# A change to a kernel

A Trainium2 kernel in Tile for eight cores. Each change is traced through the code before it is run; then its result is given, and at the end why.

## The inputs

From the reference program:

~~~python
D_MODEL = 1024
BATCH = 1
SEQ = 512
DEPTH = 2
GRID_W = 64
CTX_LEN = 256
N_MIXERS = 2
N_HEADS = 8
KV_HEADS = 2
GROUP = N_HEADS // KV_HEADS
HEAD_DIM = D_MODEL // N_HEADS
Q_DIM = N_HEADS * HEAD_DIM
KV_DIM = KV_HEADS * HEAD_DIM
AXIS_DIM = HEAD_DIM // 2
AXIS_PAIRS = AXIS_DIM // 2
ROPE_THETA = 10000.0
Q_BLOCK = 128
ATTN_SCALE = 1.0 / math.sqrt(HEAD_DIM)
POOL_WINDOWS = (2, 4, 8, 16)
POOL_GROUPS = len(POOL_WINDOWS)
POOL_CH = D_MODEL // POOL_GROUPS
D_FF = 2816
CONV_W = 3
N_MOD = 6
EPS = 1e-6
kernel_name = "hybrid_attn_pool_convffn_diffusion_trunk"
_drawn_inputs = setup_float32
def setup_float32(seed: int = 0) -> dict:
    key = jax.random.key(0)
    ks = jax.random.split(key, 32)
    f32 = jnp.float32
    n_attn = (DEPTH + N_MIXERS - 1) // N_MIXERS
    n_pool = DEPTH // N_MIXERS
    nrm = lambda k, shape, s: jax.random.normal(k, shape, f32) * s
    gain = lambda k, shape: 1.0 + 0.05 * jax.random.normal(k, shape, f32)
    return {
        "x": nrm(ks[0], (BATCH, SEQ, D_MODEL), 1.0),
        "c": nrm(ks[1], (BATCH, D_MODEL), 1.0),
        "ctx": nrm(ks[2], (BATCH, CTX_LEN, D_MODEL), 1.0),
        "c_ctx": nrm(ks[3], (D_MODEL,), 1.0),
        "w_mod": nrm(ks[4], (DEPTH, D_MODEL, N_MOD * D_MODEL), 0.5 * D_MODEL ** -0.5),
        "b_mod": nrm(ks[5], (DEPTH, N_MOD * D_MODEL), 0.02),
        "g_pre_mix": gain(ks[6], (DEPTH, D_MODEL)),
        "g_post_mix": gain(ks[7], (DEPTH, D_MODEL)),
        "g_pre_ffn": gain(ks[8], (DEPTH, D_MODEL)),
        "g_post_ffn": gain(ks[9], (DEPTH, D_MODEL)),
        "w_qkv": nrm(ks[10], (n_attn, D_MODEL, Q_DIM + 2 * KV_DIM), D_MODEL ** -0.5),
        "g_q": gain(ks[11], (n_attn, HEAD_DIM)),
        "g_k": gain(ks[12], (n_attn, HEAD_DIM)),
        "w_o": nrm(ks[13], (n_attn, Q_DIM, D_MODEL), Q_DIM ** -0.5),
        "w_pool": nrm(ks[14], (n_pool, POOL_GROUPS, POOL_CH, POOL_CH), POOL_CH ** -0.5),
        "b_pool": nrm(ks[15], (n_pool, POOL_GROUPS, POOL_CH), 0.02),
        "pool_scale": gain(ks[16], (n_pool, D_MODEL)),
        "w_up": nrm(ks[17], (DEPTH, D_MODEL, 2 * D_FF), D_MODEL ** -0.5),
        "conv_w": nrm(ks[18], (DEPTH, CONV_W, D_FF), CONV_W ** -0.5),
        "conv_b": nrm(ks[19], (DEPTH, D_FF), 0.02),
        "w_down": nrm(ks[20], (DEPTH, D_FF, D_MODEL), D_FF ** -0.5),
    }
def setup_float32(seed=0):
    import zlib
    import numpy as np
    out = dict(_drawn_inputs(seed))
    spreads = {}
    factors = {'g_pre_mix': 3.556,
     'g_post_mix': 2.795,
     'g_post_ffn': 2.804,
     'g_q': 8.0,
     'g_k': 8.0,
     'b_pool': 8.0,
     'pool_scale': 4.211,
     'conv_b': 8.0}
    for name, (base, spread) in spreads.items():
        noise = np.random.default_rng([zlib.crc32(name.encode()), seed]).standard_normal(out[name].shape)
        drawn = base * np.exp(spread * noise) if base else spread * noise
        out[name] = __import__('jax').numpy.asarray(drawn.astype(out[name].dtype))
    for name, factor in factors.items():
        out[name] = (out[name] * factor).astype(out[name].dtype)
    return out
def setup_inputs():
    return {k: jnp.asarray(v).astype(jnp.bfloat16) for k, v in setup_float32(0).items()}
~~~

## The kernel

This version passes the check below.

~~~python
import math
import ml_dtypes
import numpy as np
import concourse.bass as bass
from concourse import mybir
from concourse.libnrt import get_dma_mask_from_physical, logical_to_physical_core_id
A = mybir.ActivationFunctionType
O = mybir.AluOpType
X = mybir.AxisListType
BF = mybir.dt.bfloat16
F16 = mybir.dt.float16
F32 = mybir.dt.float32
ALL = ("core_a", "core_b", "hbm")
RG = [list(range(8))]
EPS = 1e-6
SCALE = 1.0 / math.sqrt(128.0)
INFLIGHT = 4
WARM_A, WARM_B, WARM_C = 6, 5, 3
FFM = [(0, 128), (128, 128), (256, 96)]
def input_shard_spec():
    return {
        "x": (None, ALL, None),
        "ctx": (None, ALL, None),
        "c": (None, ALL),
        "c_ctx": (ALL,),
        "w_mod": (None, ALL, None),
        "conv_w": (None, None, ALL),
        "conv_b": (None, ALL),
    }
def _tables():
    inv = 10000.0 ** (-np.arange(32, dtype=np.float64) / 32)
    t = np.arange(512)
    ang = np.stack([(t // 64)[:, None] * inv, (t % 64)[:, None] * inv], axis=1)
    cos, sin = np.cos(ang), np.sin(ang)
    C = np.stack([cos, cos], axis=2).reshape(512, 128)
    S = np.stack([-sin, sin], axis=2).reshape(512, 128)
    rope = np.zeros((8, 128, 2, 96), np.float32)
    rope[:, :, 0, 64:] = 1.0
    for r in range(8):
        rope[r, :, 0, :64] = C[r * 64:(r + 1) * 64].T
        rope[r, :, 1, :64] = S[r * 64:(r + 1) * 64].T
    own = np.zeros((8, 128, 2, 4, 64), np.float32)
    halo = np.zeros((8, 128, 4, 64), np.float32)
    for r in range(8):
        for g, w in enumerate((2, 4, 8, 16)):
            for u in range(64):
                tt = r * 64 + u
                lo, hi = max(0, tt - w // 2), min(512, tt + w - w // 2)
                for s in range(lo, hi):
                    v = 1.0 / (hi - lo) - (1.0 if s == tt else 0.0)
                    rs, us = s // 64, s % 64
                    if rs == r:
                        own[r, us, 0, g, u] = v
                        own[r, 64 + us, 1, g, u] = v
                    elif us < 8:
                        halo[r, rs * 8 + us, g, u] = v
                    else:
                        halo[r, 64 + rs * 8 + us - 56, g, u] = v
    band = np.concatenate([own.reshape(8, 128, 512), halo.reshape(8, 128, 256)], axis=2)
    return rope, band.astype(np.float16)
def _consts16():
    ident = np.eye(128)
    perm = np.zeros((128, 128))
    for d in range(128):
        perm[d ^ 32, d] = 1.0
    p = np.arange(128)
    comb = (p[:, None] % 64 == p[None, :] % 64) / 1024.0
    combc = (p[:, None] % 32 == p[None, :] % 32) / 1024.0
    return np.concatenate([ident, perm, comb, combc], axis=1).astype(np.float16)
def kernel(tc, ins, outs):
    nc = tc.nc
    out = outs[0]
    V, S, G, T, SP = nc.vector, nc.scalar, nc.gpsimd, nc.tensor, nc.sync
    rope_np, band_np = _tables()
    rope_d = nc.inline_tensor(rope_np, name="rope_tab")
    band_d = nc.inline_tensor(band_np, name="band_tab")
    c16_d = nc.inline_tensor(_consts16(), name="c16_tab")
    pid = SP.partition_id()
    SYNC = mybir.DependencyInfo(mybir.DependencyClass.Sync, mybir.DependencyReason.DATA)
    with (
        tc.sbuf_pool(name="sb", bufs=1) as sb,
        tc.sbuf_pool(name="wk", bufs=1) as wk,
        tc.psum_pool(name="pp", bufs=1) as pp,
        tc.manual_schedule(),
    ):
        def bank(name):
            return pp.tile([128, 512], F32, name=name, tag="b", bufs=8)
        recent = []
        gates = []
        def gate(i):
            gates.append(i)
        def wload(dst, src):
            i = SP.dma_start(out=dst, in_=src)
            if len(recent) >= INFLIGHT:
                tc.add_manual_dep(i.ins, recent[-INFLIGHT].ins.name, SYNC, reason="bounded prefetch")
            while gates:
                tc.add_manual_dep(i.ins, gates.pop().ins.name, SYNC, reason="after the exchange")
            recent.append(i)
        cc = sb.tile([128, 2], BF, name="cc")
        S.dma_start(out=cc[:, 0:1], in_=ins["c"].rearrange("o p -> p o"))
        S.preload_act_table_set("natural_log_exp_and_others")
        eps = sb.tile([128, 1], F32, name="eps")
        V.memset(eps[:], EPS)
        zero = sb.tile([128, 1], F32, name="zero")
        V.memset(zero[:], 0.0)
        onesb = sb.tile([128, 128], BF, name="onesb")
        V.memset(onesb[:], 1.0)
        mean = sb.tile([128, 128], BF, name="mean")
        V.memset(mean[:], 1.0 / 128)
        warm = sb.tile([128, 512], BF, name="warm")
        V.memset(warm[:], 0.0)
        def warmup(n, b=None):
            b = bank("pw") if b is None else b
            for _ in range(n):
                T.matmul(b[:], warm[:, 0:128], warm[:], start=True, stop=True)
        xf = sb.tile([128, 512], BF, name="xf")
        cf = sb.tile([64, 512], BF, name="cf")
        wm0 = sb.tile([128, 6144], BF, name="wm0", tag="wm")
        c16 = sb.tile([128, 4, 128], F16, name="c16")
        SP.dma_start(out=cc[:, 1:2], in_=ins["c_ctx"][:].unsqueeze(1))
        wload(wm0[:, 0:1024], ins["w_mod"][0, :, 0:1024])
        wload(wm0[:, 1024:2048], ins["w_mod"][0, :, 1024:2048])
        S.dma_start(out=xf[0:64, :], in_=ins["x"][0, :, 0:512])
        SP.dma_start(out=xf[64:128, :], in_=ins["x"][0, :, 512:1024])
        S.dma_start(out=c16[:], in_=c16_d[:, :].rearrange("p (k f) -> p k f", k=4))
        SP.dma_start(out=cf[0:32, :], in_=ins["ctx"][0, :, 0:512])
        S.dma_start(out=cf[32:64, :], in_=ins["ctx"][0, :, 512:1024])
        pa = sb.tile([114, 128], BF, name="pa")
        pb = sb.tile([56, 128], BF, name="pb")
        cv = sb.tile([8, 352], BF, name="cv")
        brow = sb.tile([1, 1024], BF, name="brow")
        G.dma_start(out=pa[0:96, :], in_=ins["b_mod"].rearrange("l (k p) -> (l k) p", p=128))
        G.dma_start(out=pa[96:112, :], in_=ins["g_pre_mix"].rearrange("l (k p) -> (l k) p", p=128))
        G.dma_start(out=pa[112:113, :], in_=ins["g_q"][:, :])
        G.dma_start(out=pa[113:114, :], in_=ins["g_k"][:, :])
        wkv = sb.tile([128, 8, 512], BF, name="wkv", tag="wkv")
        wq = [sb.tile([128, 8, 512], BF, name=f"wq{hq}", tag=f"wdn10{hq}") for hq in range(2)]
        wq_r = ins["w_qkv"][0].rearrange("(j p) n -> p j n", p=128)
        def load_qkv():
            for q in range(1, 4):
                wload(wkv[:, 2 * q:2 * q + 2, :], wq_r[:, 2 * q:2 * q + 2, 1024:1536])
            SP.dma_start(out=rope[:], in_=rope_d[bass.ds(pid, 1)].rearrange("o p c t -> (o p) c t"))
            load_q(0, range(4))
            load_q(1, range(3))
        def load_q(hq, qs):
            for q in qs:
                wload(wq[hq][:, 2 * q:2 * q + 2, :], wq_r[:, 2 * q:2 * q + 2, hq * 512:(hq + 1) * 512])
        def load_q1():
            load_q(1, range(3, 4))
        def load_mod0():
            for q in range(4):
                wload(wm0[:, 2048 + q * 1024:3072 + q * 1024], ins["w_mod"][0, :, 2048 + q * 1024:3072 + q * 1024])
        wload(wkv[:, 0:2, :], wq_r[:, 0:2, 1024:1536])
        rope = sb.tile([128, 2, 96], F32, name="rope")
        band = sb.tile([128, 768], F16, name="band")
        wo = sb.tile([128, 8, 1024], BF, name="wo", tag="bigB")
        wup = [None] * 2
        wdn = [[None] * 3 for l in range(2)]
        wm1 = sb.tile([128, 6144], BF, name="wm1", tag="wm")
        wpl = sb.tile([128, 4, 2, 256], BF, name="wpl")
        def load_wo():
            wo_r = ins["w_o"][0].rearrange("(j p) n -> p j n", p=128)
            for q in range(8):
                wload(wo[:, q, :], wo_r[:, q, :])
        def load_pool():
            for g in range(0, 4, 2):
                wload(wpl[:, g:g + 2], ins["w_pool"][0, g:g + 2].rearrange("g (k p) e -> p g k e", p=128))
            SP.dma_start(out=band[:], in_=band_d[bass.ds(pid, 1)].rearrange("o p f -> (o p) f"))
        def load_mod1(qs):
            for q in qs:
                wload(wm1[:, q * 1024:(q + 1) * 1024], ins["w_mod"][1, :, q * 1024:(q + 1) * 1024])
        def load_up(l, parts=range(4)):
            wup[l] = wup[l] or sb.tile([128, 8, 2, 352], BF, name=f"wup{l}", tag="wup")
            r = ins["w_up"][l].rearrange("(j p) n -> p j n", p=128)
            for part in parts:
                q, hv = part // 2, part % 2
                wload(wup[l][:, 4 * q:4 * q + 4, hv, :], r[:, 4 * q:4 * q + 4, bass.ds(pid * 352 + hv * 2816, 352)])
        def load_dn(l, m, qs=range(8)):
            r = ins["w_down"][l].rearrange("(r k) n -> k r n", k=352)
            o, n = FFM[m]
            tag = f"wdn{l}{m}" if l == 0 else ("bigA", "bigB", "wdn00")[m]
            if wdn[l][m]:
                t = None
            elif tag == "bigA":
                t = [sb.tile([128, 4, 1024], BF, name=f"wdn{l}{m}{i}", tag=f"wdn10{i}") for i in range(2)]
            else:
                w = sb.tile([128, 8, 1024], BF, name=f"wdn{l}{m}", tag=tag)
                t = [w[:, 0:4, :], w[:, 4:8, :]]
            wdn[l][m] = wdn[l][m] or t
            t = wdn[l][m]
            for q in qs:
                wload(t[q // 4][0:n, q % 4, :], r[o:o + n, q, :])
        ident, perm = c16[:, 0, :], c16[:, 1, :]
        cmb = sb.tile([128, 2, 128], F32, name="cmb")
        comb, combc = cmb[:, 0, :], cmb[:, 1, :]
        def rstd(dst, ms, bias=eps):
            n = dst.shape[0]
            S.activation(dst, ms, A.Ln, bias=bias[0:n, :])
            S.activation(dst, dst, A.Exp, scale=-0.5, bias=zero[0:n, :])
        def rstd_sqrt(dst, ms, bias=eps):
            S.activation(dst, ms, A.Sqrt, bias=bias[0:dst.shape[0], :])
            V.reciprocal(dst, dst)
        nothing = lambda *a: None
        def gather(dst, src, pattern):
            with tc.collective(replica_groups=RG, shared_outs=[dst], sems=1) as col:
                (recv,) = col.sems
                inc = col.remote_dma_broadcast_einops(dst, src, remote_sem=recv, repeat=pattern)
                col.wait_inc(recv, inc, acquire=[dst])
        pw = bank("pw")
        warmup(8, pw)
        sc = sb.tile([128, 2], F16, name="sc")
        e1 = sb.tile([128, 2], F32, name="e1")
        S.activation(e1[:], cc[:], A.Exp, scale=-1.0)
        V.tensor_scalar(e1[:], e1[:], 1.0, None, O.add)
        V.reciprocal(e1[:], e1[:])
        V.tensor_tensor(sc[:], e1[:], cc[:], O.mult)
        pm = bank("pm")
        for kj in range(16):
            T.matmul(pm[:, kj * 2:kj * 2 + 2], wm0[:, kj * 128:(kj + 1) * 128], sc[:], start=True, stop=True)
        mp = sb.tile([128, 32], F32, name="mp")
        gate(V.tensor_copy(mp[:], pm[:, 0:32]))
        load_qkv()
        ma = sb.tile([128, 8, 32], F32, name="ma")
        gather(ma[:], mp[:], "R p f -> S p R f")
        for i, n in enumerate(("g_post_mix", "g_pre_ffn", "g_post_ffn")):
            G.dma_start(out=pb[i * 16:(i + 1) * 16, :], in_=ins[n].rearrange("l (k p) -> (l k) p", p=128))
        G.dma_start(out=pb[48:56, :], in_=ins["pool_scale"].rearrange("l (k p) -> (l k) p", p=128))
        G.dma_start(out=cv[0:6, :], in_=ins["conv_w"].rearrange("l j f -> (l j) f"))
        G.dma_start(out=cv[6:8, :], in_=ins["conv_b"][:, :])
        G.dma_start(out=brow[:], in_=ins["b_pool"].rearrange("l g e -> l (g e)"))
        junkA = wk.tile([128, 512], BF, name="junkA")
        junkV = wk.tile([128, 512], BF, name="junkV")
        V.tensor_copy(cmb[:], c16[:, 2:4, :])
        r0 = sb.tile([128, 1], F32, name="r0")
        rc = sb.tile([64, 1], F32, name="rc")
        s2 = sb.tile([128, 1], F32, name="s2")
        sy = sb.tile([128, 1], F32, name="sy")
        ssc = sb.tile([64, 1], F32, name="ssc")
        ptp = bank("ptp")
        T.matmul(ptp[:, 0:114], pa[:], ident[0:114, 0:114], start=True, stop=True)
        S.activation(junkA[:], xf[:], A.Square, accum_out=sy[:])
        S.activation(junkA[0:64, :], cf[:], A.Square, accum_out=ssc[:])
        pst, pstc = bank("pst"), bank("pstc")
        T.matmul(pst[:, 0:1], comb, sy[:], start=True, stop=True)
        T.matmul(pstc[0:64, 0:1], combc[0:64, 0:64], ssc[:], start=True, stop=True)
        pcol = sb.tile([128, 114], F32, name="pcol")
        V.tensor_copy(pcol[:], ptp[:, 0:114])
        rstd(r0[:], pst[:, 0:1])
        bmod = pcol[:, 0:96].rearrange("p (l k j) -> p l k j", l=2, k=6)
        gpre = pcol[:, 96:112].rearrange("p (l j) -> p l j", l=2)
        m1 = sb.tile([128, 2, 8, 2], F32, name="m1")
        V.tensor_reduce(m1[:].rearrange("p k j v -> p (k j v)"), ma[:].rearrange("p r f -> p f r"), X.X, O.add)
        V.tensor_tensor(m1[:], m1[:], bmod[:, 0, 0:2, :].unsqueeze(3).to_broadcast([128, 2, 8, 2]), O.add)
        Gm = sb.tile([128, 2, 8], F32, name="Gm")
        V.scalar_tensor_tensor(Gm[:].rearrange("p v j -> p j v"), m1[:, 1, :, :], 1.0,
                               gpre[:, 0, :].unsqueeze(2).to_broadcast([128, 8, 2]), O.add, O.mult)
        def diag_of(r, n, name):
            d = wk.tile([128, 128], F16, name=name, tag=name)
            V.tensor_scalar(d[0:n, 0:n], ident[0:n, 0:n], r, None, O.mult)
            return d
        def transposed(b, src, n, d):
            for i in range(4):
                T.matmul(b[:, i * n:(i + 1) * n], src[0:n, i * 128:(i + 1) * 128], d[0:n, 0:n], start=True, stop=True)
        dx = diag_of(r0[:], 128, "dx")
        rstd(rc[:], pstc[0:64, 0:1])
        dc = diag_of(rc[:], 64, "dc")
        bx, bc = bank("bx"), bank("bc")
        transposed(bx, xf, 128, dx)
        transposed(bc, cf, 64, dc)
        warmup(WARM_A, pw)
        hT = sb.tile([128, 8, 96], F16, name="hT")
        t1 = wk.tile([128, 512], F32, name="t1", tag="t1")
        t2 = wk.tile([128, 512], F32, name="t2", tag="t2")
        for v, b, nt, o, t in ((0, bx, 64, 0, t1), (1, bc, 32, 64, t2)):
            n = 4 * nt * 2
            tv = t[:, 0:n].rearrange("p (h i t) -> p h i t", h=2, i=4)
            gb = Gm[:, v, :].rearrange("p (h i) -> p h i", h=2).unsqueeze(3).to_broadcast([128, 2, 4, nt])
            V.tensor_tensor(tv, b[:, 0:n].rearrange("p (i h t) -> p h i t", i=4, h=2), gb, O.mult)
            V.tensor_tensor(hT[:, :, o:o + nt], t[:, 0:n].rearrange("p (j t) -> p j t", j=8),
                            m1[:, 0, :, v].unsqueeze(2).to_broadcast([128, 8, nt]), O.add)
        nsx0 = sb.tile([128, 1], F32, name="nsx0")
        V.tensor_scalar(nsx0[:], pst[:, 0:1], -1.0, None, O.mult)
        bex0 = sb.tile([128, 1], F32, name="bex0")
        V.tensor_scalar(bex0[:], pst[:, 0:1], EPS, None, O.add)
        gq, gk = pcol[:, 112:113], pcol[:, 113:114]
        kown = sb.tile([128, 2, 96], F16, name="kown")
        vown = sb.tile([96, 256], BF, name="vown")
        kall = sb.tile([128, 8, 2, 96], F16, name="kall")
        vall = sb.tile([96, 8, 256], BF, name="vall")
        pk, pv_ = bank("pk"), bank("pv")
        for g in range(2):
            for j in range(8):
                T.matmul(pk[:, g * 96:(g + 1) * 96], wkv[:, j, g * 128:(g + 1) * 128], hT[:, j, :],
                         start=(j == 0), stop=(j == 7))
        sqk = wk.tile([128, 192], BF, name="sqk")
        S.activation(sqk[:], pk[:, 0:192], A.Square)
        rawk = wk.tile([128, 192], F16, name="rawk")
        V.tensor_scalar(rawk[:], pk[:, 0:192], gk, None, O.mult)
        psq = [bank("psq0"), bank("psq1")]
        def q_mm(heads):
            for h in heads:
                for j in range(8):
                    T.matmul(psq[h // 4][:, h % 4 * 64:h % 4 * 64 + 64], wq[h // 4][:, j, h % 4 * 128:h % 4 * 128 + 128],
                             hT[:, j, 0:64], start=(j == 0), stop=(j == 7))
        pkp, pko = bank("pkp"), bank("pko")
        def v_mm(js):
            for j in js:
                T.matmul(pv_[0:96, 0:256], hT[:, j, :], wkv[:, j, 256:512], start=(j == 0), stop=(j == 7))
        v_mm(range(4))
        T.matmul(pko[:, 0:192], mean[:], sqk[:], start=True, stop=True)
        v_mm(range(4, 6))
        T.matmul(pkp[:, 0:192], perm, rawk[:], start=True, stop=True)
        v_mm(range(6, 8))
        q_mm(range(4))
        rsk = wk.tile([128, 192], F32, name="rsk")
        rstd(rsk[:], pko[:, 0:192])
        def rope_mul(t, src, which, nh, tt):
            V.tensor_tensor(t[:, 0:nh * tt].rearrange("p (h t) -> p h t", h=nh), src.rearrange("p (h t) -> p h t", h=nh),
                            rope[:, which, 0:tt].unsqueeze(1).to_broadcast([128, nh, tt]), O.mult)
        rope_mul(t1, rawk[:], 0, 2, 96)
        rope_mul(t2, pkp[:, 0:192], 1, 2, 96)
        V.tensor_tensor(t1[:, 0:192], t1[:, 0:192], t2[:, 0:192], O.add)
        gqs = sb.tile([128, 1], F32, name="gqs")
        gate(V.tensor_tensor(kown[:].rearrange("p g t -> p (g t)"), t1[:, 0:192], rsk[:], O.mult))
        gather(kall[:], kown[:], "R p g t -> S p R g t")
        load_q1()
        load_mod0()
        load_wo()
        load_up(0)
        load_dn(0, 0, range(6))
        V.tensor_scalar(gqs[:], gq, SCALE, None, O.mult)
        q16 = [sb.tile([128, 4, 64], F16, name=f"q16{i}") for i in range(2)]
        rq = [sb.tile([128, 2], F32, name=f"rq{i}") for i in range(2)]
        nrq = [sb.tile([128, 2], F32, name=f"nrq{i}") for i in range(2)]
        raws, pqps, sqqs = {}, {}, {}
        def q_perm(i):
            rawq = raws[i] = wk.tile([128, 256], F16, name="rawq", tag="rawq", bufs=2)
            V.tensor_scalar(rawq[:], psq[i][:, 0:256], gqs[:], None, O.mult)
            pqps[i] = bank("pqp")
            T.matmul(pqps[i][:, 0:256], perm, rawq[:], start=True, stop=True)
        def q_sq(i):
            sqq = sqqs[i] = wk.tile([128, 256], BF, name="sqq", tag="sqq", bufs=2)
            S.activation(sqq[:], psq[i][:, 0:256], A.Square)
        def q_rms(i):
            pqs = bank("pqs")
            for qt in range(2):
                T.matmul(pqs[:, qt:qt + 1], sqqs[i][:, qt * 128:(qt + 1) * 128], mean[:, 0:1], start=True, stop=True)
            rstd(rq[i][:], pqs[:, 0:2])
        def q_rope(i):
            rope_mul(t1, raws[i][:], 0, 4, 64)
            rope_mul(t2, pqps[i][:, 0:256], 1, 4, 64)
            V.tensor_tensor(q16[i][:].rearrange("p h t -> p (h t)"), t1[:, 0:256], t2[:, 0:256], O.add)
        def q_neg(i):
            V.tensor_scalar(nrq[i][:], rq[i][:], -1.0, None, O.mult)
        q_perm(0)
        q_sq(0)
        q_rms(0)
        S.copy(vown[:], pv_[0:96, 0:256])
        gather(vall[:], vown[:], "R p f -> S p R f")
        q_rope(0)
        q_neg(0)
        pt2 = bank("pt2")
        T.matmul(pt2[:, 0:56], pb[:], ident[0:56, 0:56], start=True, stop=True)
        for m, (o, n) in enumerate(FFM):
            T.matmul(pt2[0:n, 64 + m * 8:72 + m * 8], cv[:, o:o + n], ident[0:8, 0:8], start=True, stop=True)
        pco2 = sb.tile([128, 56], F32, name="pco2")
        S.copy(pco2[:], pt2[:, 0:56])
        cvc = sb.tile([128, 3, 8], F32, name="cvc")
        S.copy(cvc[:, 0:2, :], pt2[:, 64:80].rearrange("p (m k) -> p m k", m=2))
        S.copy(cvc[0:96, 2, :], pt2[0:96, 80:88])
        gvec = pco2[:, 0:48].rearrange("p (n l j) -> p n l j", n=3, l=2)
        pscol = pco2[:, 48:56]
        ma2 = sb.tile([128, 8, 32], F32, name="ma2")
        pm2 = []
        def mod0_mm():
            pm2.append(bank("pm2"))
            for kj in range(32):
                T.matmul(pm2[0][:, kj:kj + 1], wm0[:, 2048 + kj * 128:2048 + (kj + 1) * 128], sc[:, 0:1], start=True, stop=True)
        def mod0_exchange():
            mp2 = sb.tile([128, 32], F32, name="mp2")
            S.copy(mp2[:], pm2[0][:, 0:32])
            gather(ma2[:], mp2[:], "R p f -> S p R f")
        def diag8(eng, col_ap, name):
            dd = wk.tile([128, 8, 128], F16, name="dd" + name, tag="ddp" if eng is G else "dd")
            eng.tensor_tensor(dd[:], ident.unsqueeze(1).to_broadcast([128, 8, 128]),
                              col_ap.unsqueeze(2).to_broadcast([128, 8, 128]), O.mult)
            return dd
        ddps = diag8(G, pscol, "ps")
        nbs, sms, Ps, sbk, dps, pTs, oTs = {}, {}, {}, {}, {}, {}, {}
        def scores(qt):
            sbk[qt] = (bank("sa"), bank("sb"))
            for hh in range(2):
                T.matmul(sbk[qt][hh][:, 0:384], q16[qt // 2][:, qt % 2 * 2:qt % 2 * 2 + 2, :], kall[:, 4 * hh:4 * hh + 4, qt // 2, :],
                         start=True, stop=True)
        def rowmax(qt, other=None, before_nb=None):
            steps = inv_sum(other) if other is not None else iter(())
            m = wk.tile([128, 2], F32, name="mx", tag="mx", bufs=4)
            for hh in range(2):
                V.tensor_reduce(m[:, hh:hh + 1], sbk[qt][hh][:, 0:384], X.X, O.max)
                next(steps, None)
            if before_nb:
                before_nb()
            n = wk.tile([128, 1], F32, name="nb", tag="nb", bufs=4)
            V.scalar_tensor_tensor(n[:], m[:, 0:1], m[:, 1:2], nrq[qt // 2][:, qt % 2:qt % 2 + 1], O.max, O.mult)
            nbs[qt] = n
            next(steps, None)
        def expo(qt, between=None):
            s = wk.tile([128, 2], F32, name="sm", tag="sm", bufs=4)
            p = wk.tile([128, 768], F16, name="P", tag="P", bufs=3)
            for hh in range(2):
                S.activation(p[:, hh * 384:(hh + 1) * 384], sbk[qt][hh][:, 0:384], A.Exp, scale=rq[qt // 2][:, qt % 2:qt % 2 + 1],
                             bias=nbs[qt][:], accum_out=s[:, hh:hh + 1])
                if between and hh == 0:
                    between()
            Ps[qt], sms[qt] = p, s
        def inv_sum(qt):
            s = sms[qt]
            ss = wk.tile([128, 1], F32, name="ss", tag="ss", bufs=2)
            V.tensor_tensor(ss[:], s[:, 0:1], s[:, 1:2], O.add)
            yield
            V.reciprocal(ss[:], ss[:])
            yield
            dps[qt] = wk.tile([128, 128], F16, name="dp", tag="dp", bufs=3)
            V.tensor_scalar(dps[qt][:], ident, ss[:], None, O.mult)
            yield
        pTb, pos = {}, {}
        def transp_mm(qt, nwarm=0):
            pTb[qt] = (bank("pt0"), bank("pt1"))
            if nwarm:
                warmup(nwarm, pTb[qt][0])
            for r in range(8):
                T.matmul(pTb[qt][r // 4][0:96, r % 4 * 128:(r % 4 + 1) * 128], Ps[qt][:, r * 96:(r + 1) * 96], dps[qt][:],
                         start=True, stop=True)
            pTs[qt] = [wk.tile([96, 4, 128], F16, name="pT", tag=f"pT{hh}", bufs=2) for hh in range(2)]
        def transp_ev(qt, hh):
            src = pTb[qt][hh][0:96, :].rearrange("p (r t) -> p r t", r=4)
            S.copy(pTs[qt][hh][:], src) if hh == 0 else V.tensor_copy(pTs[qt][hh][:], src)
        def pv_mm(qt):
            g = qt // 2
            po = bank("po")
            for r in range(8):
                T.matmul(po[:, 0:128], vall[:, r, g * 128:(g + 1) * 128], pTs[qt][r // 4][:, r % 4, :],
                         start=(r == 0), stop=(r == 7))
            pos[qt] = po
        def oT_of(qt):
            oTs[qt] = wk.tile([128, 2, 64], F16, name="oT", tag="oT", bufs=3)
            return oTs[qt][:].rearrange("p h t -> p (h t)")
        def o_ev(qt):
            S.copy(oT_of(qt), pos[qt][:, 0:128])
        def wo_part(qt):
            for cb in range(2):
                for hh in range(2):
                    for hf in range(2):
                        c0 = hf * 512 + cb * 256
                        T.matmul(psy[cb][hf * 64:(hf + 1) * 64, 0:256], oTs[qt][:, hh, :], wo[:, 2 * qt + hh, c0:c0 + 256],
                                 start=(qt == 0 and hh == 0), stop=(qt == 3 and hh == 1), tile_position=(0, 64 * hf))
        scores(0)
        scores(1)
        warmup(1)
        q_mm(range(4, 8))
        rowmax(0)
        expo(0)
        rowmax(1)
        warmup(3)
        q_perm(1)
        expo(1, lambda: q_sq(1))
        warmup(3)
        q_rope(1)
        q_rms(1)
        scores(2)
        scores(3)
        mod0_mm()
        rowmax(2, 0, lambda: q_neg(1))
        transp_mm(0, 3)
        expo(2)
        mod0_exchange()
        rowmax(3, 1)
        transp_ev(0, 0)
        transp_ev(0, 1)
        transp_mm(1, 2)
        expo(3)
        pv_mm(0)
        transp_ev(1, 0)
        for _ in inv_sum(2):
            pass
        transp_ev(1, 1)
        transp_mm(2, 1)
        o_ev(0)
        for _ in inv_sum(3):
            pass
        transp_ev(2, 0)
        transp_ev(2, 1)
        transp_mm(3)
        pv_mm(1)
        psy = [bank("psyA"), bank("psyB")]
        transp_ev(3, 0)
        transp_ev(3, 1)
        m2 = sb.tile([128, 4, 8], F32, name="m2")
        V.tensor_reduce(m2[:].rearrange("p k j -> p (k j)"), ma2[:].rearrange("p r f -> p f r"), X.X, O.add)
        V.tensor_tensor(m2[:], m2[:], bmod[:, 0, 2:6, :], O.add)
        gg = sb.tile([128, 4, 8], F32, name="gg")
        V.tensor_tensor(gg[:, 0, :], m2[:, 0, :], gvec[:, 0, 0, :], O.mult)
        ddm0 = diag8(V, gg[:, 0, :], "m0")
        o_ev(1)
        pv_mm(2)
        wo_part(0)
        wo_part(1)
        o_ev(2)
        pv_mm(3)
        o_ev(3)
        wo_part(2)
        def row_mm(dd, name):
            b = bank("row" + name)
            for h in range(2):
                T.matmul(b[h * 64:(h + 1) * 64, :], onesb[:, 0:64], dd[:, 4 * h:4 * h + 4, :], start=True, stop=True,
                         tile_position=(0, 64 * h))
            return b
        def row_of(dd, name, eng=None):
            b = row_mm(dd, name)
            r = sb.tile([128, 512], F32, name="row" + name, tag="row" + name[0], bufs=1)
            V.tensor_copy(r[:], b[:]) if eng is V else S.copy(r[:], b[:])
            return r
        rowm0 = row_of(ddm0, "m0", V)
        wo_part(3)
        V.tensor_tensor(gg[:, 1, :], m2[:, 3, :], gvec[:, 2, 0, :], O.mult)
        Gf0 = sb.tile([128, 8], F32, name="Gf0")
        V.scalar_tensor_tensor(Gf0[:], m2[:, 2, :], 1.0, gvec[:, 1, 0, :], O.add, O.mult)
        COLS = (slice(0, 256), slice(256, 512))
        def post(ps, ggrow, x, nsx, bex, apart, fill, mid=None, lnexp=False):
            t = wk.tile([128, 512], BF, name="tp", tag="t2")
            syy, sxt, stt = (wk.tile([128, 2], F32, name=n, tag=n, bufs=2) for n in ("syy", "sxt", "stt"))
            ry, v, u, rn = (wk.tile([128, 1], F32, name=n, tag=n, bufs=2) for n in ("ry", "v", "u", "rn"))
            n = 2 if apart else 1
            def square(cb):
                c = COLS[cb]
                S.activation(junkA[:, c], ps[cb][:, 0:256], A.Square, accum_out=syy[:, cb:cb + 1])
                V.tensor_tensor(t[:, c], ps[cb][:, 0:256], ggrow[:, c], O.mult)
            def dots(c, k):
                V.scalar_tensor_tensor(junkV[:, c], t[:, c], 2.0, x[:, c], O.mult, O.mult, accum_out=sxt[:, k:k + 1])
                S.activation(junkA[:, c], t[:, c], A.Square, accum_out=stt[:, k:k + 1])
            square(0)
            if apart:
                dots(COLS[0], 0)
            square(1)
            fill[2](None)
            st, st2 = bank("st"), bank("st2")
            for k in range(2):
                T.matmul(st[:, 0:1], comb, syy[:, k:k + 1], start=(k == 0), stop=(k == 1))
            if lnexp:
                rstd(ry[:], st[:, 0:1])
            else:
                S.activation(ry[:], st[:, 0:1], A.Sqrt, bias=eps[:])
            dots(COLS[1] if apart else slice(0, 512), n - 1)
            if not lnexp:
                V.reciprocal(ry[:], ry[:])
            fill[0](ps[0])
            w = wk.tile([128, 2], F32, name="w", tag="w", bufs=2)
            V.scalar_tensor_tensor(w[:, 0:n], stt[:, 0:n], ry[:], sxt[:, 0:n], O.mult, O.add, accum_out=v[:] if apart else None)
            T.matmul(st2[:, 0:1], comb, v[:] if apart else w[:, 0:1], start=True, stop=True)
            fill[1](ps[0])
            V.scalar_tensor_tensor(u[:], st2[:, 0:1], ry[:], nsx[:], O.mult, O.max)
            if lnexp:
                rstd(rn[:], u[:], bex)
            else:
                S.activation(rn[:], u[:], A.Sqrt, bias=bex[:])
                if mid:
                    mid(t, ry)
                V.reciprocal(rn[:], rn[:])
            def advance():
                n = sb.tile([128, 1], F32, name="nsx", tag="nsx", bufs=2)
                V.tensor_tensor(n[:], nsx[:], u[:], O.subtract)
                b = sb.tile([128, 1], F32, name="bex", tag="bex", bufs=2)
                V.tensor_tensor(b[:], bex[:], u[:], O.add)
                return n, b
            return t, ry, rn, advance
        def resid(t, ry, xres, name):
            xn = sb.tile([128, 512], F32, name="xr" + name, tag="xr", bufs=2)
            V.scalar_tensor_tensor(xn[:], t[:], ry[:], xres[:], O.mult, O.add)
            return xn
        psrow = sb.tile([128, 1024], F16, name="psrow")
        psr = []
        def fill_psr(b):
            for h in range(2):
                psr.append(bank("psr"))
                T.matmul(psr[h][:], onesb[:], ddps[:, 4 * h:4 * h + 4, :], start=True, stop=True)
        def dummy(n):
            return lambda b: warmup(n, b)
        ta = post(psy, rowm0, xf, nsx0, bex0, False, (fill_psr, dummy(4), nothing), lnexp=True)
        def ffn(l, tup, xres, xbf, gcol, shcol, after_h, fill, after_a):
            t, ryp, rn, advance = tup
            d = wk.tile([128, 128], F16, name="dx", tag="dx")
            S.activation(d[:], ident, A.Copy, scale=rn[:])
            d2 = wk.tile([128, 128], F16, name="d2", tag="dc")
            V.tensor_scalar(d2[:], ident, rn[:], ryp[:], O.mult, O.mult)
            bt = [bank("bf0"), bank("bf1"), bank("bf2")]
            js = [[0], [4], [1, 5], [2, 3, 6, 7]]
            def tr(i, second):
                k = min(i, 2)
                o = (i - k) * 128
                T.matmul(bt[k][:, o:o + 128], (t if second else xbf)[:, i * 128:(i + 1) * 128], (d2 if second else d)[:],
                         start=second, stop=not second)
            for i in range(4):
                tr(i, True)
                tr(i, False)
            hp = [sb.tile([128, len(j), 64], BF, name=f"h{l}{k}", tag=f"h{k}") for k, j in enumerate(js)]
            hall = [sb.tile([128, 8, len(j), 64], BF, name=f"hall{l}{k}", tag=f"hall{k}") for k, j in enumerate(js)]
            with tc.collective(replica_groups=RG, shared_outs=[x[:] for x in hall], sems=4) as col:
                for k, jj in enumerate(js):
                    for n, j in enumerate(jj):
                        hf, i = j // 4, j % 4
                        o = max(i - 2, 0) * 128 + hf * 64
                        src = bt[min(i, 2)][:, o:o + 64]
                        if k < 3:
                            V.tensor_scalar(hp[k][:, n, :], src, gcol[:, j:j + 1], shcol[:, j:j + 1], O.mult, O.add)
                        else:
                            last = S.activation(hp[k][:, n, :], src, A.Identity, scale=gcol[:, j:j + 1], bias=shcol[:, j:j + 1])
                for k in range(4):
                    inc = col.remote_dma_broadcast_einops(hall[k][:], hp[k][:], remote_sem=col.sems[k],
                                                          repeat="R p a t -> S p R a t")
                    col.wait_inc(col.sems[k], inc, acquire=[hall[k][:]])
            gate(last)
            after_h()
            xin = resid(t, ryp, xres, f"f{l}")
            sums = advance()
            pg = [None] * 3
            pv = [None] * 3
            def up(ps, m, gv, k):
                o, n = FFM[m]
                for n_, j in enumerate(js[k]):
                    T.matmul(ps[0:n, :], wup[l][:, j, gv, o:o + n], hall[k][:, :, n_, :],
                             start=(k == 0), stop=(k == 3 and n_ == 3))
            warmup(WARM_B)
            for m in range(3):
                pg[m] = bank(f"pg{m}")
            for k in range(3):
                for m in range(3):
                    up(pg[m], m, 0, k)
            fill[0]()
            gs = []
            for m, (o, n) in enumerate(FFM):
                w = lambda k: cvc[0:n, m, l * 3 + k:l * 3 + k + 1]
                up(pg[m], m, 0, 3)
                g = wk.tile([128, 512], F32, name="gs", tag="gs", bufs=3)
                S.activation(g[0:n, :], pg[m][0:n, :], A.Identity, scale=w(1), bias=cvc[0:n, m, 6 + l:7 + l])
                V.scalar_tensor_tensor(g[0:n, 1:512], pg[m][0:n, 0:511], w(0), g[0:n, 1:512], O.mult, O.add)
                V.scalar_tensor_tensor(g[0:n, 0:511], pg[m][0:n, 1:512], w(2), g[0:n, 0:511], O.mult, O.add)
                gs.append(g)
            for m, (o, n) in enumerate(FFM):
                S.activation(gs[m][0:n, :], gs[m][0:n, :], A.Silu)
            S.preload_act_table_set("sqrt_and_others")
            fill[2]()
            aall = [sb.tile([128, 8, 64], BF, name=f"aall{l}{m}", tag=f"aall{m}") for m in range(3)]
            with tc.collective(replica_groups=RG, shared_outs=[x[:] for x in aall], sems=3) as col:
                for m, (o, n) in enumerate(FFM):
                    pv[m] = bank(f"pv{m}")
                    for k in range(4):
                        up(pv[m], m, 1, k)
                    a = sb.tile([128, 8, 64], BF, name=f"a{l}{m}", tag=f"a{m}")
                    last = V.tensor_tensor(a[0:n].rearrange("p s t -> p (s t)"), gs[m][0:n, :], pv[m][0:n, :], O.mult)
                    inc = col.remote_dma_broadcast_einops(aall[m][0:n], a[0:n], remote_sem=col.sems[m],
                                                          rearrange="R p S t -> S p R t")
                    col.wait_inc(col.sems[m], inc, acquire=[aall[m][0:n]])
            gate(last)
            after_a()
            fill[3]()
            py = [bank("pyA"), bank("pyB")]
            for m, (o, n) in enumerate(FFM):
                if m == 2:
                    fill[4](xin)
                order = [(r, cb) for r in range(8) for cb in range(2)] if m < 2 else [(r, cb) for cb in range(2) for r in range(8)]
                for r, cb in order:
                    for hf in range(2):
                        c0 = hf * 512 + cb * 256
                        T.matmul(py[cb][hf * 64:(hf + 1) * 64, 0:256], aall[m][0:n, r, :],
                                 wdn[l][m][r // 4][0:n, r % 4, c0:c0 + 256],
                                 start=(m == 0 and r == 0), stop=(m == 2 and r == 7), tile_position=(0, 64 * hf))
            return py, xin, sums
        m3 = sb.tile([128, 6, 8], F32, name="m3")
        Gm1 = sb.tile([128, 8], F32, name="Gm1")
        Gf1 = sb.tile([128, 8], F32, name="Gf1")
        ma3 = sb.tile([128, 8, 16], F32, name="ma3")
        ma4 = sb.tile([128, 8, 24], F32, name="ma4")
        wps = sb.tile([128, 4, 2, 256], F16, name="wps", tag="wkv")
        brp = sb.tile([1, 1024], F16, name="brp")
        rows, dds = {}, {}
        def after_h0():
            load_dn(0, 0, range(6, 8))
            load_dn(0, 1)
            load_dn(0, 2)
            load_mod1((1, 2))
            load_pool()
            load_mod1((3, 4, 5))
            dds["f0"] = diag8(V, gg[:, 1, :], "f0")
            S.preload_act_table_set("silu_and_others")
            for h in range(2):
                S.copy(psrow[:, h * 512:(h + 1) * 512], psr[h][:])
        def fill00():
            rows["f0"] = row_of(dds["f0"], "f0")
            V.tensor_tensor(brp[:], brow[:], psrow[0:1, :], O.mult)
        mp3 = [sb.tile([128, 8 * n], F32, name=f"mp3{n}") for n in (2, 3)]
        def mod1(k0, n):
            b = bank("pm3")
            for kj in range(8 * n):
                c0 = (k0 * 8 + kj) * 128
                T.matmul(b[:, kj:kj + 1], wm1[:, c0:c0 + 128], sc[:, 0:1], start=True, stop=True)
            return S.copy(mp3[n - 2][:], b[:, 0:8 * n])
        def after_a0():
            pass
        x1b = wk.tile([128, 512], BF, name="x1b", tag="xb", bufs=2)
        def keep_x1(xin):
            S.copy(x1b[:], xin[:])
        py0, x1, sums0 = ffn(0, ta, xf, xf, Gf0[:], m2[:, 1, :], after_h0, (fill00, nothing, nothing, nothing, keep_x1), after_a0)
        xw = wk.tile([128, 512], BF, name="xw", tag="xb", bufs=2)
        def mid0(t, ry):
            V.scalar_tensor_tensor(xw[:], t[:], ry[:], x1b[:], O.mult, O.add)
        tb = post(py0, rows["f0"], x1b, *sums0, True, (lambda b: mod1(1, 2), dummy(5), dummy(2)), mid0)
        xn = sb.tile([128, 512], BF, name="xn")
        load_up(1, (0,))
        gate(V.tensor_scalar(xn[:], xw[:], tb[2][:], None, O.mult))
        load_up(1, (1,))
        halo = sb.tile([128, 2, 512], BF, name="halo")
        with tc.collective(replica_groups=RG, shared_outs=[ma3[:], halo[:]], sems=2) as col:
            mrecv, recv = col.sems
            inc3 = col.remote_dma_broadcast_einops(ma3[:], mp3[0][:], remote_sem=mrecv, repeat="R p f -> S p R f")
            inc = 0
            for e in range(2):
                for h in range(2):
                    p0 = h * 64 + e * 56
                    inc += col.remote_dma_broadcast_einops(halo[e * 64:(e + 1) * 64, h, :], xn[p0:p0 + 8, :],
                                                           remote_sem=recv, repeat="R p f -> S (R p) f")
            col.wait_inc(mrecv, inc3, acquire=[ma3[:]])
            col.wait_inc(recv, inc, acquire=[halo[:]])
        bown = band[:, 0:512].rearrange("p (h g t) -> p h g t", h=2, g=4)
        bhal = band[:, 512:768].rearrange("p (g t) -> p g t", g=4)
        pt = bank("pt")
        def pool_mm(own):
            for j in range(8):
                h, i, g = j // 4, j % 4, j // 2
                T.matmul(pt[:, j * 64:(j + 1) * 64], xn[:, i * 128:(i + 1) * 128] if own else halo[:, h, i * 128:(i + 1) * 128],
                         bown[:, h, g, :] if own else bhal[:, g, :], start=own and j == 0, stop=not own and j == 7)
        pool_mm(True)
        gate(mod1(3, 3))
        gather(ma4[:], mp3[1][:], "R p f -> S p R f")
        load_up(1, (2, 3))
        load_dn(1, 0, range(5))
        warmup(2)
        pv = psrow[:].rearrange("p (g e) -> p g e", g=4)
        def scale_pool(g):
            V.tensor_tensor(wps[:, g], wpl[:, g], pv[:, g].unsqueeze(1).to_broadcast([128, 2, 256]), O.mult)
        scale_pool(0)
        scale_pool(2)
        def mods(k0, n, ma):
            V.tensor_reduce(m3[:, k0:k0 + n, :].rearrange("p k j -> p (k j)"), ma[:].rearrange("p r f -> p f r"), X.X, O.add)
            V.tensor_tensor(m3[:, k0:k0 + n, :], m3[:, k0:k0 + n, :], bmod[:, 1, k0:k0 + n, :], O.add)
        mods(1, 2, ma3)
        V.tensor_tensor(gg[:, 2, :], m3[:, 2, :], gvec[:, 0, 1, :], O.mult)
        V.scalar_tensor_tensor(Gm1[:], m3[:, 1, :], 1.0, gpre[:, 1, :], O.add, O.mult)
        dds["m1"] = dd = wk.tile([128, 8, 128], F16, name="ddm1", tag="dd")
        for j in range(8):
            S.activation(dd[:, j, :], ident, A.Copy, scale=gg[:, 2, j:j + 1])
        scale_pool(1)
        scale_pool(3)
        pool_mm(False)
        warmup(3)
        pld = [sb.tile([128, 2, 2, 64], BF, name=f"pld{g2}") for g2 in range(2)]
        for g2 in range(2):
            V.tensor_tensor(pld[g2][:], pt[:].rearrange("p (h g k t) -> p g h k t", h=2, g=2, k=2)[:, g2],
                            Gm1[:].rearrange("p (h g k) -> p g h k", h=2, g=2)[:, g2].unsqueeze(3).to_broadcast([128, 2, 2, 64]), O.mult)
        x2 = resid(tb[0], tb[1], x1, "b")
        sums1 = tb[3]()
        pyp = [bank("pypA"), bank("pypB")]
        for g2 in range(2):
            for k in range(3):
                for h in range(2):
                    g = 2 * h + g2
                    o = pyp[g2][h * 64:(h + 1) * 64, 0:256]
                    if k == 0:
                        T.matmul(o, onesb[0:1, 0:64], brp[:, g * 256:(g + 1) * 256], start=True, stop=False,
                                 tile_position=(0, 64 * h))
                    else:
                        T.matmul(o, pld[g2][:, h, k - 1, :], wps[:, g, k - 1, :], start=False, stop=(k == 2),
                                 tile_position=(0, 64 * h))
            if g2 == 0:
                rows["m1"] = row_of(dds["m1"], "m1")
        mods(3, 3, ma4)
        V.tensor_tensor(gg[:, 3, :], m3[:, 5, :], gvec[:, 2, 1, :], O.mult)
        V.scalar_tensor_tensor(Gf1[:], m3[:, 4, :], 1.0, gvec[:, 1, 1, :], O.add, O.mult)
        tcx = post(pyp, rows["m1"], xw, *sums1, False, (dummy(2), dummy(4), dummy(2)))
        def fill11():
            rows["f1"] = row_of(dds["f1"], "f1")
        def after_h1():
            load_dn(1, 0, range(5, 8))
            load_dn(1, 1)
            load_dn(1, 2)
            S.preload_act_table_set("silu_and_others")
            dds["f1"] = diag8(V, gg[:, 3, :], "f1")
        py1, x3, _ = ffn(1, tcx, x2, xw, Gf1[:], m3[:, 3, :], after_h1, (fill11, nothing, nothing, nothing, nothing), nothing)
        t = wk.tile([128, 512], F32, name="tl", tag="t2")
        syl = wk.tile([128, 2], F32, name="syl", tag="syy", bufs=2)
        for cb, c in enumerate(COLS):
            S.activation(junkA[:, c], py1[cb][:, 0:256], A.Square, accum_out=syl[:, cb:cb + 1])
            V.tensor_tensor(t[:, c], py1[cb][:, 0:256], rows["f1"][:, c], O.mult)
        ps = bank("st")
        for k in range(2):
            T.matmul(ps[:, 0:1], comb, syl[:, k:k + 1], start=(k == 0), stop=(k == 1))
        ry = wk.tile([128, 1], F32, name="ryl", tag="ry", bufs=2)
        rstd_sqrt(ry[:], ps[:, 0:1])
        xo = [sb.tile([128, 256], BF, name=f"xo{pc}") for pc in range(2)]
        xall = [sb.tile([128, 8, 256], BF, name=f"xall{pc}", tag=("hall3", "wkv")[pc]) for pc in range(2)]
        for pc in range(2):
            c = slice(pc * 256, (pc + 1) * 256)
            V.scalar_tensor_tensor(xo[pc][:], t[:, c], ry[:], x3[:, c], O.mult, O.add)
        with tc.collective(replica_groups=RG, shared_outs=[x[:] for x in xall], sems=2) as col:
            for arm in tc.SwitchCoreId([mybir.EngineType.Pool], n=128):
                rank = arm.logical % 8
                base = arm.logical - rank
                node = arm.pa.phys - logical_to_physical_core_id(arm.logical, 0)
                root = logical_to_physical_core_id(base, 0) + node
                for pc in range(2):
                    col.remote_dma(xall[pc][:, rank, :], xo[pc][:], remote_sem=col.sems[pc], pid=root % 8,
                                   routing_id=arm.pa.rid, dma_engine_mask=get_dma_mask_from_physical(arm.pa.phys, root))
                if rank == 0:
                    peers = [logical_to_physical_core_id(base + r, 0) + node for r in range(8)]
                    inc = sum(get_dma_mask_from_physical(p, root).bit_count() for p in peers)
                    for pc in range(2):
                        col.wait_inc(col.sems[pc], inc, acquire=[xall[pc][:]])
        with tc.If(pid == 0):
            for pc in range(2):
                for h in range(2):
                    SP.dma_start(
                        out=out[0, :, h * 512 + pc * 256:h * 512 + pc * 256 + 256].rearrange("(r t) f -> t r f", r=8),
                        in_=xall[pc][h * 64:(h + 1) * 64, :, :])
~~~

## The check

Each version is built for the chip and then run in the instruction-level simulator with its race detector on. The run must end, and the outputs must be finite and agree with the reference within bounds. A version can fail by a data race, a semaphore race, a deadlock, NaN or inf, wrong values, a read of memory that it has not written, or a refusal by the build. The simulator fills memory that was never written with NaN and refuses most reads of bytes that still belong to an earlier tile. Tile gives a tile its slot at its first write; tiles of one tag take their slots in the order in which the code first writes them, while other ready work may be reordered; a deadlock over slots is found when the kernel is built. The race detector takes semaphore waits and drains, with what follows from them, as order. Queue order serves between TensorE's matmuls and transposes, except in the row-tile case below; on another engine it does not order a compute instruction's write after an earlier compute instruction's read, whatever the distance. It also counts as data races, when nothing orders them, two engines on one PSUM bank and 32-partition quadrant, reads included; two matmuls from different row tiles of one tiling mode into one bank and quadrant; and two Pool instructions in which different Q7 cores both read or both write the same 16 partitions, the cores being counted from each operand's start partition. A wait on an engine's compute instruction covers its earlier compute instructions. Most reads of SBUF or PSUM bytes last written under another tensor's name are refused, padding included.

## Change 1, to the kernel above

~~~diff
--- before.py
+++ after.py
@@ -527,7 +527,7 @@
         V.scalar_tensor_tensor(Gf0[:], m2[:, 2, :], 1.0, gvec[:, 1, 0, :], O.add, O.mult)
         COLS = (slice(0, 256), slice(256, 512))
         def post(ps, ggrow, x, nsx, bex, apart, fill, mid=None, lnexp=False):
-            t = wk.tile([128, 512], BF, name="tp", tag="t2")
+            t = wk.tile([128, 512], BF, name="tp", tag="P" if apart else "t2", bufs=3 if apart else None)
             syy, sxt, stt = (wk.tile([128, 2], F32, name=n, tag=n, bufs=2) for n in ("syy", "sxt", "stt"))
             ry, v, u, rn = (wk.tile([128, 1], F32, name=n, tag=n, bufs=2) for n in ("ry", "v", "u", "rn"))
             n = 2 if apart else 1
@@ -620,7 +620,7 @@
                     col.wait_inc(col.sems[k], inc, acquire=[hall[k][:]])
             gate(last)
             after_h()
-            xin = resid(t, ryp, xres, f"f{l}")
+            xin = resid(t, ryp, xres(), f"f{l}")
             sums = advance()
             pg = [None] * 3
             pv = [None] * 3
@@ -709,11 +709,14 @@
         x1b = wk.tile([128, 512], BF, name="x1b", tag="xb", bufs=2)
         def keep_x1(xin):
             S.copy(x1b[:], xin[:])
-        py0, x1, sums0 = ffn(0, ta, xf, xf, Gf0[:], m2[:, 1, :], after_h0, (fill00, nothing, nothing, nothing, keep_x1), after_a0)
+        py0, x1, sums0 = ffn(0, ta, lambda: xf, xf, Gf0[:], m2[:, 1, :], after_h0, (fill00, nothing, nothing, nothing, keep_x1), after_a0)
         xw = wk.tile([128, 512], BF, name="xw", tag="xb", bufs=2)
         def mid0(t, ry):
             V.scalar_tensor_tensor(xw[:], t[:], ry[:], x1b[:], O.mult, O.add)
-        tb = post(py0, rows["f0"], x1b, *sums0, True, (lambda b: mod1(1, 2), dummy(5), dummy(2)), mid0)
+        def fill_mod1(b):
+            mod1(1, 2)
+            warmup(2, b)
+        tb = post(py0, rows["f0"], x1b, *sums0, True, (fill_mod1, dummy(5), dummy(2)), mid0)
         xn = sb.tile([128, 512], BF, name="xn")
         load_up(1, (0,))
         gate(V.tensor_scalar(xn[:], xw[:], tb[2][:], None, O.mult))
@@ -756,18 +759,19 @@
         V.tensor_tensor(gg[:, 2, :], m3[:, 2, :], gvec[:, 0, 1, :], O.mult)
         V.scalar_tensor_tensor(Gm1[:], m3[:, 1, :], 1.0, gpre[:, 1, :], O.add, O.mult)
         dds["m1"] = dd = wk.tile([128, 8, 128], F16, name="ddm1", tag="dd")
-        for j in range(8):
+        for j in range(4):
             S.activation(dd[:, j, :], ident, A.Copy, scale=gg[:, 2, j:j + 1])
         scale_pool(1)
         scale_pool(3)
+        for j in range(4, 8):
+            V.tensor_scalar(dd[:, j, :], ident, gg[:, 2, j:j + 1], None, O.mult)
+        sums1 = tb[3]()
         pool_mm(False)
         warmup(3)
         pld = [sb.tile([128, 2, 2, 64], BF, name=f"pld{g2}") for g2 in range(2)]
         for g2 in range(2):
             V.tensor_tensor(pld[g2][:], pt[:].rearrange("p (h g k t) -> p g h k t", h=2, g=2, k=2)[:, g2],
                             Gm1[:].rearrange("p (h g k) -> p g h k", h=2, g=2)[:, g2].unsqueeze(3).to_broadcast([128, 2, 2, 64]), O.mult)
-        x2 = resid(tb[0], tb[1], x1, "b")
-        sums1 = tb[3]()
         pyp = [bank("pypA"), bank("pypB")]
         for g2 in range(2):
             for k in range(3):
@@ -782,10 +786,12 @@
                                  tile_position=(0, 64 * h))
             if g2 == 0:
                 rows["m1"] = row_of(dds["m1"], "m1")
-        mods(3, 3, ma4)
-        V.tensor_tensor(gg[:, 3, :], m3[:, 5, :], gvec[:, 2, 1, :], O.mult)
-        V.scalar_tensor_tensor(Gf1[:], m3[:, 4, :], 1.0, gvec[:, 1, 1, :], O.add, O.mult)
-        tcx = post(pyp, rows["m1"], xw, *sums1, False, (dummy(2), dummy(4), dummy(2)))
+        def fill_mods(b):
+            warmup(4, b)
+            mods(3, 3, ma4)
+            V.tensor_tensor(gg[:, 3, :], m3[:, 5, :], gvec[:, 2, 1, :], O.mult)
+            V.scalar_tensor_tensor(Gf1[:], m3[:, 4, :], 1.0, gvec[:, 1, 1, :], O.add, O.mult)
+        tcx = post(pyp, rows["m1"], xw, *sums1, False, (dummy(2), fill_mods, dummy(2)))
         def fill11():
             rows["f1"] = row_of(dds["f1"], "f1")
         def after_h1():
@@ -794,7 +800,7 @@
             load_dn(1, 2)
             S.preload_act_table_set("silu_and_others")
             dds["f1"] = diag8(V, gg[:, 3, :], "f1")
-        py1, x3, _ = ffn(1, tcx, x2, xw, Gf1[:], m3[:, 3, :], after_h1, (fill11, nothing, nothing, nothing, nothing), nothing)
+        py1, x3, _ = ffn(1, tcx, lambda: resid(tb[0], tb[1], x1, "b"), xw, Gf1[:], m3[:, 3, :], after_h1, (fill11, nothing, nothing, nothing, nothing), nothing)
         t = wk.tile([128, 512], F32, name="tl", tag="t2")
         syl = wk.tile([128, 2], F32, name="syl", tag="syy", bufs=2)
         for cb, c in enumerate(COLS):
~~~

### Trace

1. Diff, in order.
 - `post`: the product tile `tp` takes tag `P` with `bufs=3` when `apart`, else `t2` with `bufs=None`.
 - `ffn`: `xres` becomes a callable, evaluated as an argument of `resid`.
 - Call of `ffn(0)`: `lambda: xf`.
 - `fill_mod1`: `mod1(1, 2)` and then two matmuls into `py0[0]`.
 - `ddm1`: columns j=0..3 by ScalarE, j=4..7 by VectorE. `sums1 = tb[3]()` moves before `pool_mm(False)`, and the `x2` residual leaves its place.
 - `fill_mods`: `mods(3, 3, ma4)`, `gg[:, 3]` and `Gf1` move into the second `post` fill of layer 1's mixer.
 - Call of `ffn(1)`: a lambda builds `x2` there.

2. Tag `P`. The existing tiles are `p = wk.tile([128, 768], F16, name="P", tag="P", bufs=3)`, 1536 bytes per partition, and the new tile is 512 BF, 1024 bytes, so the slot does not grow. First writes run P0, P1, P2, P3 and then `tp`. With three slots P3 reuses P0's, and `tp` needs P1's or any other freed one. P1's last reader is `transp_mm(1, 2)`, far earlier in the code, and even P3's reader `transp_mm(3)` comes before `wo_part(3)`. Nothing later takes tag `P`. The first write of `tp` therefore waits only on earlier work.

3. Does `tp` read stale bytes of a `P` tile? `apart` is true only for `tb`. `square(0)` writes columns 0..255 and `dots(COLS[0], 0)` reads only those; `square(1)` writes 256..511 and `dots(COLS[1], 1)` reads those. `mid0` and the later residual read all 512, both halves being written by then. The reads stay within what was written under the name `tp`.

4. Tag `t2`. Its remaining order is the rope scratch `t2`, `tp` of `ta`, `tp` of `tcx`, then `tl`. The `tp` of `tcx` needs that of `ta` free; its last reader is `resid(t, ryp, xres(), "f0")` in `ffn(0)`. Had `tb[0]` stayed in `t2`, the late `x2` would have been a slot cycle under one buffer, because the `tcx` tile is written before that read. Its move to `P` removes the cycle. `bufs=None` stands where no argument stood, and a tile call with no `bufs` uses the pool's 1; the signature is not printed, so nothing more rests on it.

5. `tb[1]`, tag `ry`, two slots: `ta` in slot 0, `tb` in slot 1, `tcx` in slot 0, `ryl` in slot 1. The third needs `ta`'s readers (`d2` and the residual of `ffn(0)`), which are past. `ryl` needs `tb`'s last reader, now the `x2` residual inside `ffn(1)`; `rstd_sqrt(ry[:], ...)` comes after `ffn(1)` returns. No wait points forward.

6. Tag `xr`, two slots: `xrf0` (x1), `xrb` (x2), `xrf1` (x3). In `resid(t, ryp, xres(), f"f{l}")` arguments are evaluated first, so `xrb` is allocated and written before the outer `resid` creates `xrf1`. `xrf1` takes x1's slot, whose last read is `V.scalar_tensor_tensor(xn[:], t[:], ry[:], xres[:], ...)` of x2. That instruction precedes it on VectorE; same-queue order alone would not suffice for write after read, but Tile's slot release carries the dependency with a wait. x3 then reads `xrb`, a read after write that Tile also tracks.

7. `ffn(0)`: `xres()` returns `xf`, and `resid` uses `xres[:]`; `xbf` is still passed as a tile. In `ffn(1)`, `xw` is still `xbf`. Values match the former code, since `x2` is the same expression over `tb[0]`, `tb[1]` and x1, none of which is rewritten in between.

8. `sums1` earlier. `advance` reads `nsx`, `bex` of `sums0` and `u` of `tb`. `u` is written in `post` before, `nsx` and `bex` by the `advance` of `ta` in `ffn(0)`. Tags `nsx` and `bex` have two slots: `sums0`, `sums1`, then `ffn(1)`'s. The third needs `sums0` free; its readers are `post`'s `u`, the `Sqrt` bias and `sums1`. Tag `u`: `ta`, `tb`, `tcx`; `tcx` takes `ta`'s, which was read by `ffn(0)`'s `advance`. All earlier.

9. `fill_mod1`. `mod1` takes the bank `pm3` as before, then `warmup(2, b)` writes all 512 columns of `py0[0]`. Does any reader of that bank remain? Its readers are `square(0)` on ScalarE and VectorE; `square(1)` reads `ps[1]`, and `dots` reads SBUF `t`. Tile orders the matmul after the two reads, as it must already for `dummy(5)` on the same bank. Against earlier `py` matmuls, positions `(0, 0)` and `(0, 64)` share row 0, so no different row tiles meet. No new bank is requested, so the eight-slot order is unchanged.

10. `ddm1`. `V.tensor_scalar(dd[:, j, :], ident, gg[:, 2, j:j + 1], None, O.mult)` has F16 SBUF in and out and an fp32 `[128, 1]` scalar, the form `diag_of` uses. Loops: ScalarE j=0,1,2,3, VectorE j=4,5,6,7; all 1024 columns are covered. `row_mm` reads `dd[:, 0:4]` and `dd[:, 4:8]` later, with waits on both engines. The two engines write disjoint SBUF bytes. `ddf0`, the prior holder of tag `dd`, was read by `row_of` in `fill00`.

11. `fill_mods`. It runs after the `st2` matmul. `warmup(4, b)` equals the former `dummy(4)`. `mods(3, 3, ma4)` writes `m3[:, 3:6]` before `gg[:, 3]` and `Gf1`. Their first readers are `ffn(1)`'s `gcol`, `shcol` and `diag8` in `after_h1`, all later. Nothing in `post` before it reads them. Can VectorE's wait for `ma4` hang? Its gather was issued before the halo products and takes its data from `mod1(3, 3)`; every core sends it without needing this `post`.

12. Semaphores: no collective, `wait_inc` or `gate` moved; each increment count is untouched. The removed VectorE residual carried no wait another block relied on, since readers of `x2` now follow its new place.

13. Weighing: no fault was found. The riskiest new access is the late read of `tb[0]` in `ffn(1)`, closed by `tag="P" if apart else "t2"` together with no later user of `P`; next is x3 reusing x1's slot, closed by evaluating `xres()` first. The forecast is that the version builds and gives the same values.

Verdict before the run: it passes the check (chance of passing: 91 in 100).

### Result

The version passed the check.

## Why change 1 passed

A near version deadlocked:

~~~text
concourse.bass_interp.DeadlockException: Deadlock detected!
Tile tp_1241 (needed by I-1250, InstTensorTensor from kernel.py::537) is waiting for a slot of tag 't2' of pool 'wk' (bufs=1); all of that tag's slots are held by tp_1062.
If the tiles on a line above must be live at the same time, raise bufs= for their tag or give some of them another tag.
Core 0, ins I-1252, InstTensorTensor from kernel.py::537 deadlocked waiting for instruction I-1250, InstTensorTensor from kernel.py::537 to start in instruction I-1252
Core 0, ins I-1261, InstTensorScalarPtr from kernel.py::539 deadlocked waiting for instruction I-1250, InstTensorTensor from kernel.py::537 to complete in instruction I-1261
[cut]
~~~

From that version to this one:

~~~diff
--- before.py
+++ after.py
@@ -528,5 +528,5 @@
         COLS = (slice(0, 256), slice(256, 512))
         def post(ps, ggrow, x, nsx, bex, apart, fill, mid=None, lnexp=False):
-            t = wk.tile([128, 512], BF, name="tp", tag="t2")
+            t = wk.tile([128, 512], BF, name="tp", tag="P" if apart else "t2", bufs=3 if apart else None)
             syy, sxt, stt = (wk.tile([128, 2], F32, name=n, tag=n, bufs=2) for n in ("syy", "sxt", "stt"))
             ry, v, u, rn = (wk.tile([128, 1], F32, name=n, tag=n, bufs=2) for n in ("ry", "v", "u", "rn"))
~~~

The easiest place to break is the life of `tb[0]`. The change moves the `x2` residual out of its place before the mixer's `post` and into `lambda: resid(tb[0], tb[1], x1, "b")`, which `ffn(1, ...)` evaluates after that `post` has written its own `tp`. So two `tp` tiles are live at once.

The line that keeps this right is `tag="P" if apart else "t2", bufs=3 if apart else None`. Only the `post` that makes `tb` has `apart` true, so its product goes to tag `P`. There the four `P` tiles are read by `transp_mm`, all earlier, and nothing later takes the tag. Tag `t2`, with one slot, is left to tiles that do not overlap.

The near version differs only in that line. Its message says that `tp_1241` waits for a slot of tag `t2` with `bufs=1`, held by `tp_1062`. By the code these are the `tp` of `tcx` and that of `tb`. The holder cannot be released before the residual in `ffn(1)`. That residual reads nothing that the waiting `post` writes, but the code issues it on VectorE after the blocked multiply; the message shows a later VectorE instruction, I-1252, likewise waiting for I-1250 to start. The rule comes from the message: a tile waits while all slots of its tag are held. The build found that cycle, so no program reached a chip.

The other delayed residual hazard closes too: `xres()` is evaluated before `resid` makes the `xrf1` tile.

The trace in hindsight. Step 4 decided it: it named the slot cycle that a late `x2` would have met in `t2`, and the near run shows exactly that cycle. Steps 2 and 3 close the new home in `P`: 1024 bytes in a 1536-byte slot, and both halves written before any full read.



Step 4 left open what `bufs=None` means, as the tile call's signature is not printed. The pass settles that the builder accepts it; the near message prints `bufs=1` for `t2` without the argument. Step 6's reliance on Tile for the write after read of x1's slot is consistent with a clean race detector.

To carry over. When a change delays the last read of a tile, list the later first writes under that tile's tag: with one slot, a first write that the delayed read has to follow, here by its place on the same engine, deadlocks unless `bufs=` is raised or one of the tiles moves to a tag with a free slot.
